# A change to a kernel

A Trainium2 kernel in Tile. Each change is traced through the code before it is run; then its result is given, and at the end why.

## The inputs

From the reference program:

~~~python
D_MODEL = 1024
BATCH = 1
SEQ = 512
DEPTH = 1
HEAD_DIM = 64
NA_HEADS = 8
NA_WIDTH = NA_HEADS * HEAD_DIM
NA_ROWS = 8
NA_COLS = 16
GRID_W = 64
DIL_PAIRS = ((128, 1), (512, 4), (2048, 16))
NB_GROUPS = len(DIL_PAIRS)
NB_HEADS_PER_GROUP = 4
NB_HEADS = NB_GROUPS * NB_HEADS_PER_GROUP
NB_WIDTH = NB_HEADS * HEAD_DIM
ALIBI_MAX_EXP = 8.0
LOCAL_QBLOCK = 64
D_FF = 2816
N_IN = 3 * NA_WIDTH + 3 * NB_WIDTH + 2 * D_MODEL
NORM_EPS = 1e-6
ATTN_SCALE = HEAD_DIM ** -0.5
DEPTH_2 = 2
PLE_DIM = 256
ROPE_THETA = 10000.0
EPS = 1e-6
NEG_INF = -1e30
A_HEADS = 8
A_KV_GROUPS = 2
A_CMP_LEN = 32
A_CMP_STRIDE = 16
A_CMP_HIDDEN = 256
A_SEL_LEN = 64
A_TOPK = 16
A_WINDOW = 512
A_Q_CHUNK = 128
A_FORCE_BONUS = 1e4
B_HEADS = 8
B_KV_HEADS = 2
B_WINDOW = 128
B_BLOCK = 128
C_HEADS = 8
C_Q_RANK = 256
C_KV_RANK = 256
C_NOPE = 64
C_ROPE = 32
C_V = 64
C_Q_BLOCK = 128
D_FF_2 = int(math.ceil(8 * D_MODEL / 3 / 256)) * 256
A_Q = A_HEADS * HEAD_DIM
A_KV = A_KV_GROUPS * HEAD_DIM
def setup_inputs(seed=0):
    out = dict(first_inputs(seed))
    for name, value in second_inputs(seed + 1).items():
        if name != "x":
            out[name + "_2"] = value
    return out
def setup_inputs(seed=0):
    import zlib
    import numpy as np
    out = dict(_drawn_inputs(seed))
    spreads = {}
    factors = {'ffn2_post_g': 3.46,
     'mix_norm_2': 4.234,
     'a_cmp_pos_k_2': 8.0,
     'b_sinks_2': 8.0,
     'c_q_norm_2': 8.0,
     'c_kv_norm_2': 8.0,
     'ple_norm_2': 7.033}
    for name, (base, spread) in spreads.items():
        noise = np.random.default_rng([zlib.crc32(name.encode()), seed]).standard_normal(out[name].shape)
        drawn = base * np.exp(spread * noise) if base else spread * noise
        out[name] = jnp.asarray(drawn.astype(out[name].dtype))
    for name, factor in factors.items():
        out[name] = (out[name] * factor).astype(out[name].dtype)
    return out
~~~

## The kernel

This version passes the check below. Parts that the changes do not touch are left out, as marked.

~~~python
from contextlib import contextmanager
import numpy as np
import concourse.bass as bass
import concourse.tile as tile
from concourse import mybir
F32 = mybir.dt.float32
F32R = mybir.dt.float32r
BF16 = mybir.dt.bfloat16
I32 = mybir.dt.int32
AF = mybir.ActivationFunctionType
OP = mybir.AluOpType
AX = mybir.AxisListType
PSUM = bass.MemoryType.PSUM
T = 512
D = 1024
DFF = 2816
EPS = 1e-6
ALL = slice(0, T)
HALVES = (slice(0, T // 2), slice(T // 2, T))
class Core:
# ... lines 21 to 26 left out
        self.ph = None
# ... lines 28 to 33 left out
    def phase(self, name, **tags):
        with self.tc.tile_pool(name=name, bufs=1) as p:
            self.ph, self.tags = p, tags
            yield
        self.ph = None
    def t(self, tag, dt=F32, n=None):
        bufs, size = self.tags[tag]
        x = self.ph.tile([128, size], dt, name=tag, tag=tag, bufs=bufs)
        return x if n is None else x[:, :n]
    MAIN = {"uh": 8, "ul": 8, "x": 8, "sq": 2, "r": 1}
    def m(self, tag, dt=F32):
        return self.main.tile([128, T], dt, name=tag, tag=tag, bufs=self.MAIN[tag])
    def small(self, n=8, tag="sm"):
        if tag == "sc":
            return self.t("sc", n=n)
        return self.main.tile([128, 32], F32, name=tag, tag=tag, bufs=16 if tag == "sa" else 8)[:, :n]
# ... lines 50 to 55 left out
    def bank(self, tag=None):
        if tag is None:
            self._n += 1
            tag = self.dense[self._n % len(self.dense)]
        return self.psum.tile([128, T], F32, name="ps_" + tag, tag=tag, bufs=2)
    def split(self, hi, lo, src, scale=None):
        nc = self.nc
        if scale is None:
            nc.scalar.activation(hi, src, AF.Copy)
            nc.vector.tensor_tensor(lo, src, hi.bitcast(F32), op=OP.subtract)
        else:
            nc.scalar.activation(hi, src, AF.Copy, scale=scale)
            nc.vector.scalar_tensor_tensor(lo, src, scale, hi.bitcast(F32), op0=OP.mult, op1=OP.subtract)
# ... lines 69 to 71 left out
    def pieces(self, raw, kc, n, where=None):
        if where is None:
# ... lines 74 to 77 left out
        for h, l in pairs:
            m = min(h.shape[1] // n, kc - len(hi))
            h, l = (x[:, :m * n].rearrange("p (k n) -> p k n", k=m) for x in (h, l))
            self.split(h, l, raw[:, len(hi):len(hi) + m])
# ... lines 82 to 84 left out
    def wcols(self, w, c0, n, k0=0, kc=8, where=None):
        return list(self.wgen(w, c0, n, k0, kc, where))
    def wgen(self, w, c0, n, k0=0, kc=8, where=None):
        r = self.raw(kc, n)
        self.nc.sync.dma_start(r, w[k0 * 128:(k0 + kc) * 128, c0:c0 + n].rearrange("(k p) n -> p k n", p=128))
        for i in range(0, n, 128):
            yield self.pieces(r[:, :, i:i + 128], kc, 128, where and where[i // 128])
    def gemm(self, ps, w, xh, xl, cols=ALL):
        nc = self.nc
        kc = len(xh)
        o = ps[:, cols]
        for k in range(kc):
            nc.tensor.matmul(o, w[0][k], xh[k][:, cols], start=k == 0, stop=False)
            nc.tensor.matmul(o, w[0][k], xl[k][:, cols], start=False, stop=False)
            nc.tensor.matmul(o, w[1][k], xh[k][:, cols], start=False, stop=k == kc - 1)
    def sumsq(self, xs, cols=ALL, acc=None, tmp=None, eng=None):
        nc = self.nc
        if acc is None:
            acc = self.m("sq")
        for i, x in enumerate(xs):
            s = acc if i == 0 else self.t(tmp) if tmp else self.m("sq")
            nc.scalar.activation(s[:, cols], x[:, cols], AF.Square)
            if i:
# ... lines 108 to 114 stand in the diff
        js = range(cols.start // 128, cols.stop // 128)
        s = slice(js.start, js.stop)
        ps = self.bank(self.aside)
        for j in js:
            nc.tensor.matmul(ps[:, j:j + 1], acc[:, j * 128:(j + 1) * 128], self.ones[:, 0:1], start=True, stop=True)
        a, y, t = st[:, 0, s], st[:, 1, s], st[:, 2, s]
        nc.vector.tensor_scalar(a, ps[:, s], 1.0 / n, EPS, op0=OP.mult, op1=OP.add)
        nc.vector.tensor_scalar(y.bitcast(I32), a.bitcast(I32), -0.5, 1597463007.0, op0=OP.mult, op1=OP.add)
        for _ in range(3):
# ... lines 124 to 129 stand in the diff
            nc.vector.tensor_scalar(d, self.ident, st[:, 1, j:j + 1], None, op0=OP.mult)
            nc.tensor.matmul(ps[:, j * 128:(j + 1) * 128], self.ones, d, start=True, stop=True)
        nc.scalar.activation(r[:, cols], ps[:, cols], AF.Copy)
        return st[:, 1], r
    def gain(self, x, g):
# ... lines 135 to 147 stand in the diff
                    banks = [self.bank() for _ in three]
                    for cols in HALVES:
                        for ps, w in zip(banks, three):
                            self.gemm(ps, w, uh, ul, cols)
                for i in range(2):
                    if f == 0 and tail:
                        psg = banks[i]
                    else:
                        psg = self.bank()
                        self.gemm(psg, pg[i], uh, ul)
                    if f == 0 and tail and i == 0:
                        psu = banks[2]
                    else:
                        psu = self.bank()
                        self.gemm(psu, next(pu), uh, ul)
                    g = self.t("ft")
                    nc.vector.tensor_tensor(g, psg, rstd, op=OP.mult)
                    nc.scalar.activation(g, g, AF.Silu)
                    u = self.t("ft")
                    nc.vector.tensor_tensor(u, psu, rstd, op=OP.mult)
                    nc.vector.tensor_tensor(u, u, g, op=OP.mult)
                    h, l = self.t("hh", F32R), self.t("hl", F32R)
# ... lines 170 to 192 stand in the diff
    c = {}
    p = np.arange(128)
    cols = np.zeros((128, 8), np.float32)
    inv64 = np.power(np.float32(10000.0), -np.arange(0, 64, 2, dtype=np.float32) / np.float32(64))
    inv32 = np.power(np.float32(10000.0), -np.arange(0, 32, 2, dtype=np.float32) / np.float32(32))
    cols[:, 0] = inv64[p % 32]
    cols[:, 1] = np.where(p % 64 < 32, -1.0, 1.0)
    cols[:, 2] = inv32[p % 16]
    cols[:, 3] = np.where(p % 32 < 16, -1.0, 1.0)
    cols[:, 4] = p >= 31
    c["c_cols"] = cols
    c["c_ident"] = np.eye(128, dtype=np.float32)
    k = np.arange(128)
    causal = np.where(k[None, :] > p[:, None], NEG, 0.0)
    band = np.where(k[None, :] <= p[:, None], NEG, 0.0)
    n = np.arange(32)
    cmp_ = np.stack([np.where((16 * n[None, :] + 31 <= 128 * j + p[:, None]) & (n[None, :] < 31), 0.0, NEG)
                     for j in range(4)], 1).reshape(128, 128)
    c["c_mask"] = np.concatenate([band, causal, cmp_], 1).astype(np.float32)
    slopes = np.exp2(np.float32(-8.0) * (np.arange(12, dtype=np.float32) + np.float32(1.0)) / np.float32(12))
    slopes = slopes.astype(np.float32)
    d0 = np.full((128, 4, 4, 128), NEG, np.float32)
    for j in range(4):
        kk = np.arange(256)
        rel = kk[None, :] - 64 - p[:, None]
        b = np.where(np.abs(rel) <= 64, -(slopes[j] * np.abs(rel).astype(np.float32)), NEG).astype(np.float32)
# ... lines 219 to 222 left out
    d1 = np.zeros((128, 4, 128), np.float32)
    d2 = np.zeros((128, 4, 128), np.float32)
    rel = np.abs(k[None, :] - p[:, None])
    same = (k[None, :] // 32) == (p[:, None] // 32)
    for j in range(4):
        d1[:, j] = np.where(rel <= 64, -(slopes[4 + j] * (4 * rel).astype(np.float32)), NEG)
        d2[:, j] = np.where(same, -(slopes[8 + j] * (16 * rel).astype(np.float32)), NEG)
    c["c_dil"] = np.concatenate([d0.reshape(128, -1), d1.reshape(128, -1), d2.reshape(128, -1)], 1)
    return c
WSTART = (0, 8, 24, 32)
BVAR = (0, 1, 1, 2)
class Block1(Core):
    def setup1(self, a):
        nc = self.nc
        c = self.const
        self.ident = c.tile([128, 128], F32, name="ident")
        nc.sync.dma_start(self.ident, a["c_ident"])
        rows = ["ffn1_pre_g", "ffn1_post_g", "mix_pre_g", "mix_post_g", "ffn2_pre_g", "ffn2_post_g",
                "mix_norm_2", "ffn_norm_2", "ple_norm_2", "final_norm_2", "c_q_norm_2", "c_kv_norm_2"]
        g = self.dtile()
        nc.vector.memset(g, 0.0)
        self.gidx = {}
        r = 0
        for n in rows:
            flat = a[n].rearrange("a b -> (a b)") if len(a[n].shape) == 2 else a[n]
            k = flat.shape[0] // 128
            self.gidx[n] = r
            nc.scalar.dma_start(g[r:r + k], flat.rearrange("(r p) -> r p", p=128))
            r += k
        ps = self.bank()
        nc.tensor.transpose(ps[:, 0:128], g, self.ident)
        self.gains = c.tile([128, 128], F32, name="gains")
        nc.vector.tensor_copy(self.gains, ps[:, 0:128])
        for n in ("ffn1_post_g", "ffn2_post_g"):
            i = self.gidx[n]
            nc.vector.tensor_scalar(self.gains[:, i:i + 8], self.gains[:, i:i + 8], 0.5, None, op0=OP.mult)
# ... lines 259 to 280 stand in the diff
    def spill(self, X, k):
        xd = self.dram.tile([8, 128, T], F32, name=f"x_spill{k}")
        for c in range(8):
            self.nc.gpsimd.dma_start(xd[c], X[c])
        return xd
    def post_norm(self, X, F, gname, nxt, acc, row, tmp):
        nc = self.nc
        accf, accx = self.t(acc), self.m("sq")
# ... lines 289 to 311 stand in the diff
            if part == 0:
                F[oc] = self.t("f")
                nc.scalar.activation(F[oc], ps, AF.Copy)
            else:
                f = F[oc][:, cols]
                nc.vector.tensor_tensor(f, f, ps[:, cols], op=OP.add)
        new = None
        def tail(cols):
            nonlocal new
# ... lines 321 to 327 stand in the diff
        m = self.dram.tile([3, 16, 8, 15, 32], F32, name="na_m")
        b = self.dram.tile([8, 16, 8, 3, 256], F32, name="na_b")
        neg = self.t("neg")
        nc.gpsimd.memset(neg, NEG)
        flat = m.rearrange("v q h r c -> (v q h r c)").rearrange("(p n) -> p n", p=128)
        for i in range(0, 1440, 480):
            nc.gpsimd.dma_start(flat[:, i:i + 480], neg[:, 0:480])
        rpb = a["na_rpb"][0]
        for v, (cb, ws) in enumerate(((0, 0), (1, 8), (3, 32))):
            for qc in range(16):
                col = cb * 16 + qc
                c0 = min(max(col - 8, 0), 48)
                nc.gpsimd.dma_start(m[v, qc, :, :, c0 - ws:c0 - ws + 16], rpb[:, :, c0 - col + 15:c0 - col + 31])
# ... lines 341 to 345 left out
    def gates(self, w, uh, ul, R, n, name):
        nc = self.nc
        gd = self.dram.tile([n, 128, T], F32, name=name)
        for c in range(0, n, 2):
            for e, p in enumerate(self.wgen(w, c * 128, 256)):
                ps = self.bank()
                self.gemm(ps, p, uh, ul)
                t = self.t("gt")
                nc.vector.tensor_tensor(t, ps, R, op=OP.mult)
                nc.scalar.activation(t, t, AF.Tanh, scale=0.5)
                nc.gpsimd.dma_start(gd[c + e], t)
                yield gd
    def branch(self, gd, w, O, hl, merged, mtag="x"):
# ... lines 359 to 361 left out
        for o in O:
            if isinstance(o, tuple):
                h, l = o
            else:
                h, l = self.m(hl[0], F32R), self.m(hl[1], F32R)
                if len(o.shape) == 2:
                    self.split(h, l, o)
# ... lines 369 to 371 left out
            oh.append(h)
            ol.append(l)
        for c0 in range(0, 8, 2):
            for e, p in enumerate(self.wgen(w, c0 * 128, 256, 0, n)):
                c = c0 + e
# ... lines 377 to 379 left out
                self.gemm(ps, p, oh, ol)
                if merged[c] is None:
                    merged[c] = self.m(mtag)
                    nc.vector.scalar_tensor_tensor(merged[c], g, 1.0, ps, op0=OP.add, op1=OP.mult)
                else:
                    nc.vector.scalar_tensor_tensor(g, g, 1.0, ps, op0=OP.add, op1=OP.mult)
                    nc.vector.tensor_tensor(merged[c], merged[c], g, op=OP.add)
                yield c
    def mix1(self, X, U, a):
        nc = self.nc
        w_in = a["w_in"][0]
        uh, ul, rc, R = U
        R8 = self.t("r8")
        nc.vector.tensor_scalar(R8, R, 0.125, None, op0=OP.mult)
        xd = self.spill(X, "b1")
        def vals(c0, dst):
# ... lines 396 to 412 left out
        def proj(c0, n=128):
# ... lines 414 to 442 left out
        for c in range(4):
            po = self.bank("o")
            for hp in range(2):
# ... lines 446 to 451 left out
                for cb in range(4):
                    st = self.small(tag="sa")
# ... lines 454 to 461 left out
                    pt = self.bank("t")
# ... lines 463 to 509 left out
        def dil_scores(jp):
# ... lines 511 to 524 left out
            for g in range(3):
                both = None
                for hp in range(2):
# ... lines 528 to 531 left out
                    if g == 0:
                        pt = self.t("vw")
                    else:
                        both = self.t("vw") if hp == 0 else both
                        pt = both[:, hp * 512:hp * 512 + 512]
# ... lines 537 to 593 left out
        def dil_values(jp, P, coef):
            for g in range(3):
                po = self.bank("o")
                nk = 2 if g == 0 else 1
                for hp in range(2):
                    hs = slice(hp * 64, hp * 64 + 64)
                    j = 2 * jp + hp
                    for t0 in range(0, 4, 4 // nk):
                        pt = self.bank("t").rearrange("p (t n q) -> p t n q", n=nk, q=128)
# ... lines 603 to 620 left out
        parts = [dil_scores(jp) for jp in range(2)]
# ... lines 622 to 627 left out
        for _ in self.branch(gd[0:8], a["w_branch_a"][0], OA, ("uh", "ul"), merged):
            pass
        for c in self.branch(gd[8:16], a["w_branch_b"][0], OB, ("uh", "ul"), merged):
# ... lines 631 to 633 left out
            l = l2[:, (c % 2) * T:(c % 2 + 1) * T]
            self.split(h, l, merged[c], scale=0.5)
            mh.append(h)
            ml.append(l)
        self.wide()
        F = []
        for c in range(8):
            if c % 2 == 0:
                f2 = self.t("vb")
            F.append(f2[:, (c % 2) * T:(c % 2 + 1) * T])
        for c in range(0, 4, 2):
            for e, w in enumerate(self.wcols(a["w_out"][0], c * 128, 256)):
                ps = self.bank()
                self.gemm(ps, w, mh, ml)
                nc.scalar.activation(F[c + e], ps, AF.Copy)
# ... lines 649 to 651 left out
        pw = self.wcols(a["w_out"][0], 512, 256, where=[[("vw", "vw")], [("vb", "vb")]])
        pw += self.wcols(a["w_out"][0], 768, 256, where=[[("p", "p"), ("p", "pts")], [("rt", "rt"), ("rt", "pts")]])
        step, U = self.post_norm(X, F, "mix_post_g", "ffn2_pre_g", "bias", "bias", "gt")
        for cols in HALVES:
            for c in range(4):
                ps = self.bank()
                self.gemm(ps, pw[c], mh, ml, cols)
                nc.scalar.activation(F[4 + c][:, cols], ps[:, cols], AF.Copy)
            step(cols)
        return U
    _flip = 0
    def copy(self, out, in_):
        self._flip ^= 1
        if self._flip:
            self.nc.scalar.activation(out, in_, AF.Copy)
        else:
            self.nc.vector.tensor_copy(out, in_)
    def expo(self, out, s, st):
        nc = self.nc
        nc.vector.tensor_scalar(st[:, 1:2], st[:, 0:1], -1.0, None, op0=OP.mult)
        nc.scalar.activation(out, s, AF.Exp, bias=st[:, 1:2], accum_out=st[:, 2:3])
        return out
    def diag(self, st):
        nc = self.nc
        nc.vector.reciprocal(st[:, 3:4], st[:, 2:3])
        d = self.dtile()
        nc.vector.tensor_scalar(d, self.ident, st[:, 3:4], None, op0=OP.mult)
        return d
class Block2(Block1):
    def setup2(self, a):
        nc = self.nc
        c = self.const
        self.cols = c.tile([128, 8], F32, name="cols")
        nc.sync.dma_start(self.cols, a["c_cols"])
        m = self.t("s2")
        nc.sync.dma_start(m[:, 0:384], a["c_mask"])
        self.mask = c.tile([128, 256], BF16, name="mask")
        nc.vector.tensor_copy(self.mask, m[:, 0:256])
        self.cmask = c.tile([128, 128], F32, name="cmask").rearrange("p (j n) -> p j n", j=4)
        nc.vector.tensor_copy(self.cmask.rearrange("p j n -> p (j n)"), m[:, 256:384])
        self.identb = c.tile([128, 128], BF16, name="identb")
        nc.vector.tensor_copy(self.identb, self.ident)
        pi = self.t("s2", I32)
        nc.gpsimd.dma_start(pi, a["positions_2"].partition_broadcast(128))
        pos = self.t("s2")
# ... lines 697 to 714 stand in the diff
        s = table(self.cols[:, 0:1], True)
        nc.scalar.activation(s, s, AF.Sin)
# ... lines 717 to 731 stand in the diff
        nc.gpsimd.dma_start(self.sink[:, 0:16], a["b_sinks_2"].rearrange("l h -> (l h)").partition_broadcast(128))
        nc.vector.tensor_scalar(self.sink[:, 16:32], self.sink[:, 0:16], -1.0, None, op0=OP.mult)
        t = self.t("s2")
        for i, n in enumerate(("a_cmp_pos_k_2", "a_cmp_pos_v_2")):
            for l in range(2):
                r = 32 * i + 16 * l
                nc.gpsimd.dma_start(t[r:r + 16, 0:128], a[n][l].rearrange("(j e) d -> j (e d)", e=2))
        ps = self.bank()
        nc.tensor.transpose(ps[:, 0:64], t[0:64, 0:128], self.ident[0:64, 0:64])
        self.cpos = c.tile([128, 2, 2, 16], F32, name="cpos")
        nc.vector.tensor_copy(self.cpos.rearrange("p a b c -> p (a b c)"), ps[:, 0:64])
    def tab(self, i):
        t = self.t("cs")
        self.nc.sync.dma_start(t, self.tabs[i])
        return t
    def rope(self, ps, cosr, sinr, fast=False):
        nc = self.nc
        t, w = self.t("rt"), self.t("rt")
        nc.scalar.activation(t, ps, AF.Copy)
        for q in range(4):
            o = q ^ 1
            if fast:
                self.copy(w[32 * q:32 * q + 32], ps[32 * o:32 * o + 32])
# ... lines 755 to 758 left out
        nc.vector.tensor_tensor(t, t, w, op=OP.add)
        return t
    def stack_q(self, t, scale):
        out = []
        for i in range(2):
# ... lines 764 to 766 left out
            self.split(q[s], q[o], t[s], scale=scale)
            out.append(q)
        return out
    def stack_k(self, t):
        nc = self.nc
        out = []
        for i in range(2):
# ... lines 774 to 776 left out
            self.split(h[s], l[s], t[s])
            nc.gpsimd.dma_start(h[o], h[s])
            nc.gpsimd.dma_start(l[o], l[s])
            out.append((h, l))
        return out
    def causal_rows(self, j, scores, P):
        nc = self.nc
        w = 128 * (j + 1)
        ps = self.bank("s")
        n = max(w, 256)
        mms = scores(j, n)
        for i, (l, r) in enumerate(mms):
# ... lines 789 to 791 left out
        st = self.small(tag="sa")
        nc.vector.tensor_reduce(st[:, 0:1], ps[:, 0:w], axis=AX.X, op=OP.max, negate=True)
        nc.scalar.activation(P[:, 0:w], ps[:, 0:w], AF.Exp, bias=st[:, 0:1], accum_out=st[:, 1:2])
        nc.vector.reciprocal(st[:, 2:3], st[:, 1:2])
        return st[:, 2:3]
    def causal_pair(self, pair, scores, gate, values, po, first, last):
        nc = self.nc
        nk = 2 * pair + 2
        PH = self.t("pp", F32R, nk * 256).rearrange("p (k q) -> p k q", q=256)
        PL = self.t("pp", F32R, nk * 256).rearrange("p (k q) -> p k q", q=256)
        nc.gpsimd.memset(PH[:, nk - 1, 0:128].bitcast(F32), 0.0)
        nc.gpsimd.memset(PL[:, nk - 1, 0:128].bitcast(F32), 0.0)
        for jj in range(2):
# ... lines 805 to 808 left out
            if gate is None:
                nc.vector.tensor_scalar(dg, self.ident, rs, None, op0=OP.mult)
            else:
                nc.vector.tensor_scalar(dg, self.ident, rs, gate(j), op0=OP.mult, op1=OP.mult)
            pt = self.bank("t").rearrange("p (k q) -> p k q", q=128)
            for k in range(j + 1):
                nc.tensor.matmul(pt[:, k], P[:, k * 128:(k + 1) * 128], dg, start=True, stop=True)
            self.split(PH[:, 0:j + 1, jj * 128:jj * 128 + 128], PL[:, 0:j + 1, jj * 128:jj * 128 + 128],
                       pt[:, 0:j + 1])
        o = po[:, pair * 256:pair * 256 + 256]
        for k in range(nk):
            v = values(k)
            nc.tensor.matmul(o, v, PH[:, k], start=first and k == 0, stop=False)
            nc.tensor.matmul(o, v, PL[:, k], start=False, stop=last and k == nk - 1)
    def join(self, po, dst):
        nc = self.nc
        t = self.t("ot")
# ... lines 826 to 856 stand in the diff
        uh, ul, rc, R = U
        xd = self.spill(X, i)
        cosr, sinr = self.tab(0), self.tab(1)
        nc.vector.tensor_tensor(cosr, cosr, R, op=OP.mult)
        nc.vector.tensor_tensor(sinr, sinr, R, op=OP.mult)
        def proj(c0, n=128):
            for w in self.wcols(w_in, c0, n):
                ps = self.bank()
                self.gemm(ps, w, uh, ul)
                yield ps
        VS = [self.t("v", F32R).rearrange("p (m g d) -> p m g d", m=4, g=2) for _ in range(2)]
# ... lines 868 to 878 left out
        for m in range(4):
# ... lines 880 to 882 left out
            for k in range(8):
                nc.tensor.matmul(po, uh[k][:, ts], pcs[k][0], start=k == 0, stop=False)
                nc.tensor.matmul(po, uh[k][:, ts], pcs[k][1], start=False, stop=False)
                nc.tensor.matmul(po, ul[k][:, ts], pcs[k][0], start=False, stop=k == 7)
            for b in range(2):
                self.split(VS[b][:, m, :, 0:64], VS[b][:, m, :, 64:128],
                           ps[:, b * 128:b * 128 + 128].rearrange("p (g d) -> p g d", g=2), scale=rc[:, m:m + 1])
            nc.vector.tensor_scalar(G[:, m], ps[:, 256:280], rc[:, m:m + 1], None, op0=OP.mult)
        nc.scalar.activation(G, G, AF.Tanh, scale=0.5)
        nc.vector.tensor_scalar(G, G, 0.5, 0.5, op0=OP.mult, op1=OP.add)
        nc.vector.tensor_scalar(G[:, 0, 0:24:3], G[:, 0, 0:24:3], self.cols[:, 4:5], None, op0=OP.mult)
        flat = self.compress_in(i, proj, cosr, sinr, R)
        KS = self.stack_k(self.rope(next(proj(768)), cosr, sinr))
        QA = []
        def queries_a(c0):
            for ps in proj(c0, 256):
                QA.extend(self.stack_q(self.rope(ps, cosr, sinr), 0.125))
                yield
        self.pump(queries_a(0), 2)
        cmp_ = self.compress(a, i, flat)
        next(cmp_)
        KW = self.stack_k(self.rope(next(proj(1024)), cosr, sinr))
        next(cmp_)
        next(cmp_)
        next(cmp_)
        KC, VC = next(cmp_)
# ... lines 909 to 912 left out
        OA, OB, OC = ([self.dram.tile([2, 128, T], F32, name=f"o{n}{c}_{i}") for c in range(4)] for n in "abc")
        OC.pop()
        def gates():
            nonlocal gd
            for gd in self.gates(a["w_branch_gate_2"][i], uh, ul, R, 24, f"gates2_{i}"):
                yield
        def branches():
            yield from self.branch(gd[0:8], a["w_branch_a_2"][i], OA, ("uh", "uh"), merged, "ul")
            yield from self.branch(gd[8:16], a["w_branch_b_2"][i], OB, ("uh", "uh"), merged, "ul")
        def queries_b():
            for c0 in (1304, 1560):
                for ps in proj(c0, 256):
# ... lines 925 to 934 left out
        for h, _ in enumerate(self.nsa(QA, KS, KW, KC, VS, VC, G, OA)):
            self.pump(*plan[h])
        for _ in self.swa(QB, *kb, i, OB):
            self.pump(gts, 1)
        for h, _ in enumerate(self.mla(lat, a, i, OC)):
# ... lines 940 to 978 left out
    def compress_in(self, i, proj, cosr, sinr, R):
        nc = self.nc
        out = []
        for kv in range(2):
# ... lines 983 to 988 left out
            F = self.t("pp").rearrange("p (j g n) -> p j g n", j=16, g=2)
            nc.gpsimd.memset(F[:, :, :, 31:32], 0.0)
            pos = self.cpos[:, kv, i]
# ... lines 992 to 1040 left out
    def nsa(self, Q, KS, KW, KC, VS, VC, G, O):
        nc = self.nc
        for h in range(8):
# ... lines 1044 to 1049 left out
            st = self.small(16, "sa").rearrange("p (k j) -> p k j", k=4)
# ... lines 1051 to 1060 left out
            pt = self.bank("t")
# ... lines 1062 to 1079 left out
    def values_b(self, ps, R):
        nc = self.nc
        t = self.t("rt")
        nc.vector.tensor_tensor(t, ps, R, op=OP.mult)
        pt = self.bank()
# ... lines 1085 to 1089 left out
    def swa(self, Q, K, V, i, O):
        nc = self.nc
        for h in range(8):
# ... lines 1093 to 1097 left out
            st = self.small(20, "sa").rearrange("p (k j) -> p k j", k=5)
# ... lines 1099 to 1126 left out
            for pair in range(2):
                pt = self.bank("t").rearrange("p (b q) -> p b q", q=128)
# ... lines 1129 to 1150 left out
    def latents(self, a, i, proj, w_in, uh, ul, R, out):
        nc = self.nc
        res = []
        for c0, gname in ((2072, "c_q_norm_2"), (2328, "c_kv_norm_2")):
# ... lines 1155 to 1161 left out
            col, row = self.rstd(self.sumsq(ts), 256, "cs")
# ... lines 1163 to 1175 left out
        ps = self.bank()
# ... lines 1177 to 1191 left out
    def mla(self, lat, a, i, O):
        nc = self.nc
        ((qh, ql, qrow, _), (kh, kl, krow, kcol)), pe = lat
        scale = 96.0 ** -0.5
        mt = []
        for e in range(2):
            m = self.tab(2 + e)
            nc.vector.scalar_tensor_tensor(m, m, scale, qrow, op0=OP.mult, op1=OP.mult)
            mt.append(m)
# ... lines 1201 to 1207 left out
        for m in range(4):
# ... lines 1209 to 1215 left out
            self.split(v[:, :, 0:64], v[:, :, 64:128], ps.rearrange("p (h n) -> p h n", h=8), scale=kcol[:, m:m + 1])
            V.append(v)
        for h0 in range(0, 8, 2):
# ... lines 1219 to 1231 left out
            self.gemm(ps, [[x[:, 0:128] for x in w] for w in wp], kh, kl)
# ... lines 1233 to 1235 left out
            for e in range(2):
                s = slice(64 * e, 64 * e + 64)
                hk, lk = self.t("k", F32R), self.t("k", F32R)
                self.split(hk[s], lk[s], t[s])
# ... lines 1240 to 1242 left out
                K.append((hk, lk))
                ps = self.bank()
                self.gemm(ps, [[x[:, 128 + 128 * e:256 + 128 * e] for x in w] for w in wp], qh, ql)
                x = self.t("rt")
                nc.vector.tensor_tensor(x, ps, mt[e], op=OP.mult)
                hq, lq = self.t("q", F32R), self.t("q", F32R)
                self.split(hq, lq, x)
                Q.append((hq, lq))
            ot = self.t("oc", F32R), self.t("oc", F32R)
            for e in range(2):
# ... lines 1253 to 1256 left out
                            (Q[e][1][:, s], K[e][0][:, 0:n])]
                for pair in range(2):
                    self.causal_pair(pair, scores, None, lambda k: V[k][:, h0 + e], po, True, True)
                self.join(po, [x[64 * e:64 * e + 64] for x in ot])
                if e and h0 < 6:
                    self.store_o(ot, O[h0 // 2])
                elif e:
                    O.append(ot)
# ... lines 1265 to 1281 stand in the diff
        s = 2.0 ** (bits - 1 - np.floor(np.log2(abs(x))))
        h = np.floor(x * s) / s
        out.append(float(h))
        x -= h
    out.append(float(np.float32(x)))
    return out
TWO_PI = _parts(2 * np.pi, 9, 3)
HALF_PI = [float(np.float32(np.pi / 2)), float(np.float32(np.pi / 2 - float(np.float32(np.pi / 2))))]
def emit(tc, a, out):
    from contextlib import ExitStack
    with ExitStack() as ctx:
# ... lines 1293 to 1301 stand in the diff
            U = k.mix1(X, U, a)
        with k.phase("ffn2", hh=(12, 512), hl=(12, 512), ft=(4, 512), f=(8, 512), s2=(4, 512), s2m=(2, 512)):
# ... lines 1304 to 1313 stand in the diff
        'a_cmp_pos_v_2', 'a_cmp_w1_v_2', 'a_cmp_w2_v_2', 'b_sinks_2', 'c_q_norm_2', 'c_w_q_up_2', 'c_kv_norm_2',
        'c_w_kv_up_2', 'w_branch_gate_2', 'w_branch_a_2', 'w_branch_b_2', 'w_branch_c_2', 'w_out_2', 'ffn_norm_2',
        'w_ffn_gate_2', 'w_ffn_up_2', 'w_ffn_down_2', 'ple_norm_2', 'w_ple_proj_2', 'w_ple_gate_2', 'final_norm_2']
def kernel(**inputs):
    import concourse.bacc as _bacc
    from concourse.bass_utils import run_bass_kernel_spmd as _run
    nc = _bacc.Bacc("TRN2", target_bir_lowering=False, num_devices=1)
    arrays = {n: np.ascontiguousarray(inputs[n]) for n in _INS}
# ... lines 1322 to 1324 left out
    out = nc.dram_tensor("y_out", (1, T, D), F32, kind="ExternalOutput").ap()
# ... lines 1326 to 1329 left out
~~~

## The check

Each version is built for the chip and then run in the instruction-level simulator with its race detector on. The run must end, and the outputs must be finite and agree with the reference within bounds. A version can fail by a data race, a semaphore race, a deadlock, NaN or inf, wrong values, a read of memory that it has not written, or a refusal by the build. The simulator fills memory that was never written with NaN and refuses most reads of bytes that still belong to an earlier tile. Tile gives a tile its slot at its first write; tiles of one tag take their slots in the order in which the code first writes them, while other ready work may be reordered; a deadlock over slots is found when the kernel is built.

## Change 1, to the kernel above

~~~diff
--- before.py
+++ after.py
@@ -108,7 +108,7 @@
                 (eng or nc.vector).tensor_tensor(acc[:, cols], acc[:, cols], s[:, cols], op=OP.add)
         return acc
     def stat(self, row=True):
-        return self.small(16).rearrange("p (k j) -> p k j", k=4), self.m("r") if row is True else self.t(row)
+        return self.small(16).rearrange("p (k j) -> p k j", k=4), self.m("r") if row is True else row and self.t(row)
     def rstd(self, acc, n, row=True, cols=ALL, stat=None):
         nc = self.nc
         st, r = stat or self.stat(row)
@@ -124,6 +124,8 @@
             nc.vector.tensor_tensor(t, y, y, op=OP.mult)
             nc.vector.scalar_tensor_tensor(t, t, -0.5, a, op0=OP.mult, op1=OP.mult)
             nc.vector.scalar_tensor_tensor(y, t, 1.5, y, op0=OP.add, op1=OP.mult)
+        if r is None:
+            return st[:, 1], r
         ps = self.bank(self.aside)
         for j in js:
             d = self.dtile("dr")
@@ -135,13 +137,13 @@
         h, l = self.m("uh", F32R), self.m("ul", F32R)
         self.split(h, l, x, scale=g)
         return h, l
-    def ffn(self, uh, ul, rstd, wg, wu, wd, sink, tail=None):
+    def ffn(self, uh, ul, rstd, wg, wu, wd, sink, tail=None, first=None):
         nc = self.nc
         parts = [(0, 6), (6, 6), (12, 6), (18, 4)] if tail else [(0, 8), (8, 8), (16, 6)]
-        for pi, (f0, nf) in enumerate(parts):
+        def up(f0, nf):
             hh, hl = [], []
             for f in range(f0, f0 + nf, 2):
-                pg = self.wcols(wg, f * 128, 256)
+                pg = first if first and f == 0 else self.wcols(wg, f * 128, 256)
                 pu = self.wgen(wu, f * 128, 256)
                 if f == 0 and tail:
                     three = pg + [next(pu)]
@@ -170,23 +172,30 @@
                     self.split(h, l, u)
                     hh.append(h)
                     hl.append(l)
-            if tail and pi == 3:
-                pd = []
-                for oc in range(0, 8, 2):
-                    pd += self.wcols(wd, oc * 128, 256, f0, nf, [[("hh", "hl")]] * 2)
-                for cols in HALVES:
-                    for oc in range(8):
-                        ps = self.bank()
-                        self.gemm(ps, pd[oc], hh, hl, cols)
-                        sink(pi, oc, ps, cols)
-                    tail(cols)
-                break
+            return hh, hl
+        last = len(parts) - 1
+        hid = []
+        for pi, (f0, nf) in enumerate(parts[:-1] if tail else parts):
+            hid.append(up(f0, nf))
+            if tail and pi == last - 1:
+                hid.append(up(*parts[last]))
             for oc in range(0, 8, 2):
                 pd = self.wcols(wd, oc * 128, 256, f0, nf)
                 for i in range(2):
                     ps = self.bank()
-                    self.gemm(ps, pd[i], hh, hl)
+                    self.gemm(ps, pd[i], *hid[pi])
                     sink(pi, oc + i, ps, ALL)
+        if tail:
+            f0, nf = parts[last]
+            pd = []
+            for oc in range(0, 8, 2):
+                pd += self.wcols(wd, oc * 128, 256, f0, nf, [[("hh", "hl")]] * 2)
+            for cols in HALVES:
+                for oc in range(8):
+                    ps = self.bank()
+                    self.gemm(ps, pd[oc], *hid[last], cols)
+                    sink(last, oc, ps, cols)
+                tail(cols)
 NEG = -1e30
 DILS = (1, 4, 16)
 def shape_constants():
@@ -259,22 +268,25 @@
     def gcol(self, name, c):
         i = self.gidx[name] + c
         return self.gains[:, i:i + 1]
-    def load_x(self, x):
-        nc = self.nc
-        toks = []
-        for j in range(4):
-            t = self.t("xt")
-            nc.sync.dma_start(t, x[j * 128:(j + 1) * 128])
-            toks.append(t)
-        X = []
-        for c in range(8):
-            ps = self.bank()
-            for j in range(4):
-                nc.tensor.transpose(ps[:, j * 128:(j + 1) * 128], toks[j][:, c * 128:(c + 1) * 128], self.ident)
-            xt = self.m("x")
-            nc.vector.tensor_copy(xt, ps)
-            X.append(xt)
-        return X
+    def load_x(self, x, gname):
+        nc = self.nc
+        X, uh, ul = ([f() for _ in range(8)] for f in (lambda: self.m("x"), lambda: self.m("uh", F32R),
+                                                       lambda: self.m("ul", F32R)))
+        for cols in HALVES:
+            toks = []
+            for j in range(cols.start, cols.stop, 128):
+                t = self.t("xt")
+                nc.sync.dma_start(t, x[j:j + 128])
+                toks.append(t)
+            for c in range(8):
+                ps = self.bank()
+                for j, t in enumerate(toks):
+                    nc.tensor.transpose(ps[:, j * 128:(j + 1) * 128], t[:, c * 128:(c + 1) * 128], self.ident)
+                ps = ps[:, 0:256]
+                self.copy(X[c][:, cols], ps)
+                self.split(uh[c][:, cols], ul[c][:, cols], ps, scale=self.gcol(gname, c))
+            yield
+        yield X, (uh, ul) + self.rstd(self.sumsq(X), D)
     def start_norm(self, X, gname, g0=0):
         U = [self.gain(X[c], self.gcol(gname, g0 + c)) for c in range(8)]
         return [u[0] for u in U], [u[1] for u in U]
@@ -289,23 +301,22 @@
         sf, sx = self.stat(row), self.stat()
         uh, ul = [self.m("uh", F32R) for _ in range(8)], [self.m("ul", F32R) for _ in range(8)]
         def step(cols):
-            r = self.rstd(self.sumsq(F, cols, accf, tmp, nc.gpsimd), D, cols=cols, stat=sf)[1][:, cols]
-            late = cols.stop == T
-            if late:
-                self.sumsq(X, HALVES[0], accx, tmp, nc.gpsimd)
-            for c in range(8):
-                f, x = F[c][:, cols], X[c][:, cols]
-                (nc.gpsimd if c % 2 and not late else nc.vector).tensor_tensor(f, f, r, op=OP.mult)
-                nc.vector.scalar_tensor_tensor(x, f, self.gcol(gname, c), x, op0=OP.mult, op1=OP.add)
-                self.split(uh[c][:, cols], ul[c][:, cols], x, scale=self.gcol(nxt, c))
-            if late:
-                self.sumsq(X, cols, accx, tmp)
-                self.rstd(accx, D, stat=sx)
+            r = self.rstd(self.sumsq(F, cols, accf, tmp, nc.gpsimd), D, cols=cols, stat=sf)[1]
+            if cols.stop < T:
+                return
+            for cols in HALVES:
+                for c in range(8):
+                    f, x = F[c][:, cols], X[c][:, cols]
+                    (nc.gpsimd if c % 2 else nc.vector).tensor_tensor(f, f, r[:, cols], op=OP.mult)
+                    nc.vector.scalar_tensor_tensor(x, f, self.gcol(gname, c), x, op0=OP.mult, op1=OP.add)
+                    self.split(uh[c][:, cols], ul[c][:, cols], x, scale=self.gcol(nxt, c))
+                self.sumsq(X, cols, accx, tmp, nc.gpsimd if cols.stop < T else nc.vector)
+            self.rstd(accx, D, stat=sx)
         return step, (uh, ul, sx[0][:, 1], sx[1])
     def norm(self, X, gname, g0=0):
         uh, ul = self.start_norm(X, gname, g0)
         return (uh, ul) + self.rstd(self.sumsq(X), D)
-    def ffn1(self, X, U, a, post, nxt, wg, wu, wd):
+    def ffn1(self, X, U, a, post, nxt, wg, wu, wd, first=None):
         nc = self.nc
         F = [None] * 8
         def sink(part, oc, ps, cols):
@@ -321,7 +332,7 @@
             if new is None:
                 new = self.post_norm(X, F, post, nxt, "ft", "ft", "ft")
             new[0](cols)
-        self.ffn(U[0], U[1], U[3], a[wg][0], a[wu][0], a[wd][0], sink, tail)
+        self.ffn(U[0], U[1], U[3], a[wg][0], a[wu][0], a[wd][0], sink, tail, first)
         return new[1]
     def na_tables(self, a):
         nc = self.nc
@@ -697,18 +708,18 @@
         nc.vector.tensor_copy(pos, pi)
         def table(inv, shift):
             ang = self.t("s2")
-            nc.vector.tensor_scalar(ang, pos, inv, None, op0=OP.mult)
+            nc.gpsimd.tensor_scalar(ang, pos, inv, None, op0=OP.mult)
             k = self.t("s2")
-            nc.vector.tensor_scalar(k, ang, float(1 / (2 * np.pi)), 0.25 if shift else 0.0, op0=OP.mult, op1=OP.add)
-            nc.vector.tensor_scalar(k, k, 12582912.0, None, op0=OP.add)
-            nc.vector.tensor_scalar(k, k, -12582912.0, None, op0=OP.add)
+            nc.gpsimd.tensor_scalar(k, ang, float(1 / (2 * np.pi)), 0.25 if shift else 0.0, op0=OP.mult, op1=OP.add)
+            nc.gpsimd.tensor_scalar(k, k, 12582912.0, None, op0=OP.add)
+            nc.gpsimd.tensor_scalar(k, k, -12582912.0, None, op0=OP.add)
             for part in TWO_PI:
-                nc.vector.scalar_tensor_tensor(ang, k, -part, ang, op0=OP.mult, op1=OP.add)
+                nc.gpsimd.scalar_tensor_tensor(ang, k, -part, ang, op0=OP.mult, op1=OP.add)
             if shift:
                 for part in HALF_PI:
-                    nc.vector.tensor_scalar(ang, ang, part, None, op0=OP.add)
+                    nc.gpsimd.tensor_scalar(ang, ang, part, None, op0=OP.add)
             lim = 3.1415925
-            nc.vector.tensor_scalar(ang, ang, lim, -lim, op0=OP.min, op1=OP.max)
+            nc.gpsimd.tensor_scalar(ang, ang, lim, -lim, op0=OP.min, op1=OP.max)
             return ang
         self.tabs = self.dram.tile([4, 128, T], F32, name="tabs")
         mt = [self.t("s2m"), self.t("s2m")]
@@ -717,15 +728,15 @@
         nc.gpsimd.dma_start(self.tabs[0], s)
         s = table(self.cols[:, 0:1], False)
         nc.scalar.activation(s, s, AF.Sin)
-        nc.vector.tensor_scalar(s, s, self.cols[:, 1:2], None, op0=OP.mult)
+        nc.gpsimd.tensor_scalar(s, s, self.cols[:, 1:2], None, op0=OP.mult)
         nc.gpsimd.dma_start(self.tabs[1], s)
         cs, sn = table(self.cols[:, 2:3], True), table(self.cols[:, 2:3], False)
         nc.scalar.activation(cs, cs, AF.Sin)
         nc.scalar.activation(sn, sn, AF.Sin)
         for i, r in ((0, 64), (1, 0)):
-            nc.vector.memset(mt[i][64 - r:128 - r], 1.0)
-            nc.vector.tensor_copy(mt[i][r:r + 32], cs[r:r + 32])
-            nc.vector.tensor_scalar(mt[i][r + 32:r + 64], sn[r + 32:r + 64], self.cols[r + 32:r + 64, 3:4], None,
+            nc.gpsimd.memset(mt[i][64 - r:128 - r], 1.0)
+            nc.gpsimd.tensor_copy(mt[i][r:r + 32], cs[r:r + 32])
+            nc.gpsimd.tensor_scalar(mt[i][r + 32:r + 64], sn[r + 32:r + 64], self.cols[r + 32:r + 64, 3:4], None,
                                     op0=OP.mult)
             nc.gpsimd.dma_start(self.tabs[2 + i], mt[i])
         self.sink = c.tile([128, 32], F32, name="sink")
@@ -826,31 +837,36 @@
         nc.scalar.activation(t[0:64], po[64:128], AF.Copy)
         nc.vector.tensor_tensor(t[0:64], po[0:64], t[0:64], op=OP.add)
         self.split(dst[0], dst[1], t[0:64])
-    def layer(self, X, U, a, i):
+    def layer(self, X, U, a, i, out):
         nc = self.nc
         with self.phase(f"mix2_{i}", cs=(4, 512), rt=(4, 512), q=(8, 512), k=(8, 512), v=(4, 1024), kc=(2, 256),
                         gt=(2, 512), p=(3, 512), pp=(4, 1024), c=(2, 512), ot=(1, 512), oc=(3, 512)):
             self.mix2(X, U or self.norm(X, "mix_norm_2", 8 * i), a, i)
-        with self.phase(f"ffn2_{i}", hh=(12, 512), hl=(12, 512), ft=(6, 512), pt=(1, 1024), pl=(4, 512)):
+        with self.phase(f"ffn2_{i}", hh=(12, 512), hl=(12, 512), ft=(8, 512), pt=(1, 1024), pl=(4, 512), pq=(8, 256)):
             uh, ul, _, R = self.norm(X, "ffn_norm_2", 8 * i)
             def sink(part, oc, ps, cols):
                 nc.vector.tensor_tensor(X[oc], X[oc], ps, op=OP.add)
             self.ffn(uh, ul, R, a["w_ffn_gate_2"][i], a["w_ffn_up_2"][i], a["w_ffn_down_2"][i], sink)
             ph, pl = self.embed(a["p_2"][i, 0])
             uh, ul, _, R = self.norm(X, "ple_norm_2", 8 * i)
+            end = self.finish(X, out) if i else None
             for c in range(0, 8, 2):
-                pp = self.wcols(a["w_ple_proj_2"][i], c * 128, 256, 0, 2)
+                pp = self.wcols(a["w_ple_proj_2"][i], c * 128, 256, 0, 2, [[("pq", "pq")]] * 2)
                 pg = self.wcols(a["w_ple_gate_2"][i], c * 128, 256)
-                for e in range(2):
-                    ps = self.bank()
-                    self.gemm(ps, pg[e], uh, ul)
-                    t = self.t("ft")
-                    nc.vector.tensor_tensor(t, ps, R, op=OP.mult)
-                    nc.scalar.activation(t, t, AF.Sigmoid)
-                    ps = self.bank()
-                    self.gemm(ps, pp[e], ph, pl)
-                    nc.vector.tensor_tensor(t, t, ps, op=OP.mult)
-                    nc.vector.tensor_tensor(X[c + e], X[c + e], t, op=OP.add)
+                for cols in HALVES if i and c == 6 else [ALL]:
+                    for e in range(2):
+                        ps = self.bank()
+                        self.gemm(ps, pg[e], uh, ul, cols)
+                        t = self.t("ft")[:, cols]
+                        nc.vector.tensor_tensor(t, ps[:, cols], R[:, cols], op=OP.mult)
+                        nc.scalar.activation(t, t, AF.Sigmoid)
+                        ps = self.bank()
+                        self.gemm(ps, pp[e], ph, pl, cols)
+                        nc.vector.tensor_tensor(t, t, ps[:, cols], op=OP.mult)
+                        x = X[c + e][:, cols]
+                        nc.vector.tensor_tensor(x, x, t, op=OP.add)
+                        if i:
+                            end(c + e, cols)
     def mix2(self, X, U, a, i):
         nc = self.nc
         w_in = a["w_in_2"][i]
@@ -1265,17 +1281,30 @@
                 yield
     def finish(self, X, out):
         nc = self.nc
-        R = self.rstd(self.sumsq(X), D)[1]
-        for c in range(8):
-            nc.vector.scalar_tensor_tensor(X[c], X[c], self.gcol("final_norm_2", c), R, op0=OP.mult, op1=OP.mult)
-        for j in range(4):
-            for c0 in (0, 4):
-                ps = self.bank()
-                for c in range(4):
-                    nc.tensor.transpose(ps[:, c * 128:(c + 1) * 128], X[c0 + c][:, j * 128:(j + 1) * 128], self.ident)
-                o = self.t("ft")
-                self.copy(o, ps)
-                nc.sync.dma_start(out[j * 128:(j + 1) * 128, c0 * 128:(c0 + 4) * 128], o)
+        acc, stat = self.m("sq"), self.stat(None)
+        def step(c, cols):
+            x = X[c][:, cols]
+            s = acc if c == 0 else self.t("ft")
+            nc.scalar.activation(s[:, cols], x, AF.Square)
+            if c:
+                nc.vector.tensor_tensor(acc[:, cols], acc[:, cols], s[:, cols], op=OP.add)
+            (nc.vector if c > 5 else nc.gpsimd).tensor_scalar(x, x, self.gcol("final_norm_2", c), None, op0=OP.mult)
+            if c < 7:
+                return
+            y = self.rstd(acc, D, cols=cols, stat=stat)[0]
+            for j in range(cols.start // 128, cols.stop // 128):
+                for c0 in (0, 4):
+                    ps = self.bank()
+                    for c in range(4):
+                        nc.tensor.transpose(ps[:, c * 128:(c + 1) * 128], X[c0 + c][:, j * 128:(j + 1) * 128],
+                                            self.ident)
+                    o = self.t("ft")
+                    if c0:
+                        nc.scalar.activation(o, ps, AF.Copy, scale=y[:, j:j + 1])
+                    else:
+                        nc.vector.tensor_scalar(o, ps, y[:, j:j + 1], None, op0=OP.mult)
+                    nc.sync.dma_start(out[j * 128:(j + 1) * 128, c0 * 128:(c0 + 4) * 128], o)
+        return step
 def _parts(x, bits, n):
     out = []
     for _ in range(n - 1):
@@ -1293,9 +1322,12 @@
         k = Block2(tc.nc, tc, ctx)
         with k.phase("ffn1", hh=(12, 512), hl=(12, 512), ft=(4, 512), f=(8, 512), xt=(4, 1024), neg=(1, 480)):
             k.setup1(a)
-            X = k.load_x(a["x"][0])
-            U = k.norm(X, "ffn1_pre_g")
-            U = k.ffn1(X, U, a, "ffn1_post_g", "mix_pre_g", "ffn1_w_gate", "ffn1_w_up", "ffn1_w_down")
+            ld = k.load_x(a["x"][0], "ffn1_pre_g")
+            next(ld)
+            first = k.wcols(a["ffn1_w_gate"][0], 0, 256)
+            next(ld)
+            X, U = next(ld)
+            U = k.ffn1(X, U, a, "ffn1_post_g", "mix_pre_g", "ffn1_w_gate", "ffn1_w_up", "ffn1_w_down", first)
             k.na_tables(a)
         with k.phase("mix1", q=(10, 512), vw=(6, 1024), vb=(6, 1024), bias=(2, 768), p=(3, 512), pts=(2, 512),
                      rt=(3, 512), gt=(2, 512), ob=(2, 512), r8=(1, 512), sc=(6, 32), stats=(2, 72)):
@@ -1304,10 +1336,8 @@
             U = k.ffn1(X, U, a, "ffn2_post_g", "mix_norm_2", "ffn2_w_gate", "ffn2_w_up", "ffn2_w_down")
             k.setup2(a)
         for i in range(2):
-            k.layer(X, U, a, i)
+            k.layer(X, U, a, i, out[0])
             U = None
-        with k.phase("end", ft=(4, 512)):
-            k.finish(X, out[0])
 _INS = ['x', 'ffn1_pre_g', 'ffn1_w_gate', 'ffn1_w_up', 'ffn1_w_down', 'ffn1_post_g', 'mix_pre_g', 'w_in', 'na_rpb',
         'w_branch_a', 'w_branch_b', 'w_out', 'mix_post_g', 'ffn2_pre_g', 'ffn2_w_gate', 'ffn2_w_up', 'ffn2_w_down',
         'ffn2_post_g', 'p_2', 'positions_2', 'mix_norm_2', 'w_in_2', 'a_cmp_pos_k_2', 'a_cmp_w1_k_2', 'a_cmp_w2_k_2',
~~~

### Trace

1. The hunks in order.
- `stat`: `row=None` gives no row tile.
- `rstd`: returns early when `r is None`.
- `ffn`: gains `first` and an inner `up`; with `tail`, `up` of part 3 moves ahead of the down pass of part 2. Tags `hh`, `hl` (12 each), `ft`.
- `load_x`: a generator by halves; writes `x`, `uh`, `ul` from a PSUM bank; tags `xt`, `sq`, `r`.
- `post_norm.step`: the residual update of both halves moves into the second call. Tags `ft`, `bias`, `gt`, `sq`.
- `ffn1`: passes `first` on.
- `setup2`: SBUF arithmetic moves from `nc.vector` to `nc.gpsimd`. Tags `s2` (4), `s2m` (2).
- `layer`: `ft` 6 to 8, new `pq=(8, 256)`, `end` called per chunk.
- `finish`: becomes a closure; scale by `y` after the transpose.
- `emit`: prefetch of `first` between the halves; phase `end` removed.

2. `stat(None)`: `None is True` fails, `row and ...` gives `None`. In `finish`, `stat` is a non-empty tuple, so `st, r = stat or self.stat(row)` takes it and `rstd` returns after the Newton steps. Column j of `y` holds one value per token of block j, written for `js` in `cols` before it is read.

3. Do the `hh` slots suffice in `ffn` with `tail`? Parts are (0,6), (6,6), (12,6), (18,4), `last = 3`.
- pi=0: 6 tiles in slots 0 to 5, read by down 0.
- pi=1: 6 more, and part 0's slots come free after down 0.
- pi=2: `up(12, 6)` then `up(18, 4)`: 10 live tiles. Their allocation needs only down 1, which is issued earlier.
- Tail `pd`: eight calls of `pieces` with `[("hh", "hl")]`, each 4×128 = 512 elements, so one `hh` and one `hl` tile each. With part 3's 4 tiles that is 12. Two slots are free at once, six come free when down 2 has read `hid[2]`. Down 2 is issued before and needs nothing from these tiles.
The count is exactly 12 = `bufs`, with no cycle. `hid[3]` is part 3, appended at pi=2. Without `tail`, `last = 2` and the loop runs parts 0, 1, 2 as before.

4. `first` holds two weight pieces from before the second half of `load_x` until the gemms at f=0. `three = pg + [next(pu)]` already keeps three pieces live. Between `first` and that `next(pu)` only the rest of `load_x` runs, and none of it takes a weight piece. The pool of the default pieces is in lines left out.

5. `load_x`: half 0 loads rows 0 and 128, half 1 rows 256 and 384, four `xt` tiles in four slots. Transposes write `ps[:, 0:128]` and `ps[:, 128:256]`; only `ps[:, 0:256]` is read. The `split` now takes `src` in PSUM: `scalar_tensor_tensor(lo, src, scale, hi.bitcast(F32), ...)` has one PSUM tensor input, and the Trainium skill (PSUM — Partial Sum Buffer) allows one per VectorE instruction. ScalarE and VectorE both read that bank; Tile serialises such pairs within one tile. The eight `x`, `uh`, `ul` tiles are first written in order c=0..7. The three `next(ld)` calls meet the two bare yields and the final one. `sumsq(X)` runs after both halves are written.

6. `post_norm.step`, first call `cols=0:256`: `sumsq(F)` writes `accf[:, 0:256]`, `rstd` writes `r[:, 0:256]`, then return. Second call writes 256:512 of both, then both halves of `r` are read. In `ffn1` `accf` and the row take 2 of 4 `ft` slots and the temporaries rotate through the other 2, each released after its add. In `mix1` the two `bias` slots hold `accf` and the row, `gt` the temporaries. `uh` is now first written later than before; earlier readers of the old `uh` are the up gemms, all issued earlier. `accx` half 0 is written at i=0 by `Square` before any add; `rstd(accx, ...)` with `ALL` follows both halves. The rebinding `for cols in HALVES` comes after the last use of the argument. `F` half 1 has its final sink before the second call.

7. `setup2` on GpSimd. All operands are SBUF tiles, so the PSUM ban does not apply. The instruction kinds moved are `tensor_scalar` with immediates, `tensor_scalar` with a `[P, 1]` pointer (`inv`, `self.cols[:, 1:2]`), `memset`, `tensor_copy`, and `nc.gpsimd.scalar_tensor_tensor(ang, k, -part, ang, ...)`. Is the last one an instruction of this engine? The Trainium skill (GPSIMD Engine Reference) names `tensor_tensor`, `memset`, `tensor_copy`, `iota` and the partition reduction for GpSimd. The Trainium skill (VectorE: DVE Perf Modes) names `scalar_tensor_tensor` among Vector instructions only. The printed passing code has it on `nc.vector` alone. It needs two streams, a scalar and two chained operations. No printed line shows GpSimd can take it, so this suspicion stays open. It is met at build time, three times per `table` call. Partition starts of 0, 32, 64 and 96 are unchanged. Each operation reads the partitions it writes, and Tile orders the chain on `ang` and `k`. The rounding constant 12582912.0 is added and removed in two separate fp32 instructions, as before.

8. `layer`: `pp` with kc=2, n=128 needs 256 elements, one `pq` pair per piece, four tiles per c. Trips c=0 and 2 fill eight slots; c=4 reuses those freed by c=0's gemms. Space grows by 2×2 KiB for `ft` and 8×1 KiB for `pq`, 12 KiB per partition. Phase `ffn2_i` totals 24+24+16+4+8+8 = 84 KiB. Phase `mix2` totals 8+8+16+16+16+2+4+6+16+4+2+6 = 104 KiB and fits, so 84 fits.

9. `finish`, i=1. `acc` is one `sq` tile, first written at `end(0, ALL)`, after the `sumsq` tiles of `norm` are read. Calls: c=0..5 with `ALL`, then 6 and 7 on 0:256, then 6 and 7 on 256:512. `Square` reads `x` before the gain overwrites it, a write-after-read Tile orders. The gemms read `uh`, `ul`, not `X`, so scaling `X` early is safe. At (7, 0:256) `acc[:, 0:256]` holds all eight squares; j=0,1 are stored, then j=2,3. After the transpose tokens lie on partitions and `y[:, j:j + 1]` matches them. The inner `for c in range(4)` rebinds `c` after its last use. All 512×1024 outputs are written once. `R` of the ple norm keeps the single `r` slot, and `finish` asks for none.

10. Weighing. Slots, first writes and values close in steps 2 to 6, 8 and 9. The open fault is `scalar_tensor_tensor` issued on `nc.gpsimd` in `table`, which would stop the build before any simulation. The pointer-scalar forms on GpSimd carry a smaller risk of the same kind. The forecast is a refusal by the build; should the engine accept these instructions, no other fault was found.

Verdict before the run: the build refuses it (chance of passing: 35 in 100).

### Result

The version was refused by the build.

~~~text
ValueError: I-9987: Engine Pool is invalid for TensorScalarPtr instruction. Must be DVE. A scalar_tensor_tensor runs only on the Vector engine (DVE), and the compiler refuses the program. Use nc.vector.scalar_tensor_tensor
  line 1357, in kernel: emit(tc, args, out)
  line 1337, in emit: k.setup2(a)
  line 726, in setup2: s = table(self.cols[:, 0:1], True)
  line 717, in table: nc.gpsimd.scalar_tensor_tensor(ang, k, -part, ang, op0=OP.mult, op1=OP.add)
~~~

## Trying a fix

Step 7 found this fault. I-9987 names Engine Pool and TensorScalarPtr for `nc.gpsimd.scalar_tensor_tensor(ang, k, -part, ang, ...)` at line 717, reached from line 726. That call must return to `nc.vector`. No other printed line issues this operation on `nc.gpsimd`.

~~~diff
--- before.py
+++ after.py
@@ -715,5 +715,5 @@
             nc.gpsimd.tensor_scalar(k, k, -12582912.0, None, op0=OP.add)
             for part in TWO_PI:
-                nc.gpsimd.scalar_tensor_tensor(ang, k, -part, ang, op0=OP.mult, op1=OP.add)
+                nc.vector.scalar_tensor_tensor(ang, k, -part, ang, op0=OP.mult, op1=OP.add)
             if shift:
                 for part in HALF_PI:
~~~

The three subtractions of `TWO_PI` parts return to the engine the message asks for, and Tile orders them between the GpSimd steps on `ang` and `k`. No tile is added, so `s2` stays at four. The `tensor_scalar` with pointer `inv` stands before line 717 and was not refused there, which lowers the risk for the other moved lines. A fault in left-out pools, such as that of the pieces held by `first`, could still show. A pass is likely. Chance of passing: 80 in 100.

The patched version passed the check.

The run confirms that the patched version builds and meets the check, including the code behind the refusal; it was not run on a chip. The patch cures the fault. It gives up a part of the change: one operation per `TWO_PI` part returns to `nc.vector`, between GpSimd steps on `ang` and `k`. Splitting it into a product and a subtraction could keep it on GpSimd, at the price of a tile for the product.

## Why change 1 failed

The rule that decides the case comes from the message: a `scalar_tensor_tensor` runs only on the Vector engine. Before the change the loop over `TWO_PI` issued it on `nc.vector`, which is what made it legal there. The other kinds of operation that `table` moved to GpSimd are accepted by the build, since the patched version keeps them there and passes.

On a chip. The build refuses this version, so no program exists and nothing reaches a chip.

The trace in hindsight. Step 7 decided it: it singled out the right instruction and placed the fault at build time. It argued from what the skill lists and from the passing code's usage, not from a stated rule; the message supplies the rule. One remark of step 6 holds for `ffn1` only: in `mix1` the earlier `uh` tiles are not read by up gemms but by others, among them those of `gates`. These are also issued earlier, so the conclusion stands. The smaller doubt in step 10, pointer-scalar `tensor_scalar` on GpSimd, is settled for the check: the patched version keeps those lines and passes. It also keeps all that steps 2 to 6, 8 and 9 traced, including the 84 KiB phase, though no run tested any of those hunks alone. Step 4 rested on left-out lines for the pool of the weight pieces and said so; the passing run shows no fault there.

To carry over. When a block of elementwise work is moved from `nc.vector` to `nc.gpsimd`, check each instruction kind separately, because `scalar_tensor_tensor` is refused there. It can stay on `nc.vector` while its neighbours move; if it is split into two instructions instead, recount the live tiles of the tag that holds the new temporary.
